# Re-paced SSD branch with a new causal-mask scheme, paired FFN gate/up evacuation with a fused last column block, and shifted mixer task delays

A Trainium2 kernel in Tile, reviewed for correctness before it was run.

## The reference

~~~python
import jax, jax.numpy as jnp
from jax import lax
import numpy as np
D_MODEL = 1024
BATCH = 1
SEQ = 256
DEPTH = 2
ATTN_HEADS = 8
ATTN_HEAD_DIM = 128
ATTN_WIDTH = ATTN_HEADS * ATTN_HEAD_DIM
MOBA_BLOCK = 256
MOBA_TOPK = 3
MOBA_QUERY_BLOCK = 32
SSM_HEADS = 16
SSM_HEAD_DIM = 64
SSM_WIDTH = SSM_HEADS * SSM_HEAD_DIM
SSM_GROUPS = 2
SSM_STATE = 128
SSM_CONV = 4
SSM_CHUNK = 128
SSM_CONV_CH = SSM_WIDTH + 2 * SSM_GROUPS * SSM_STATE
SGU_GROUPS = 8
SGU_GROUP_DIM = 128
SGU_WIDTH = SGU_GROUPS * SGU_GROUP_DIM
SGU_CHUNK = 128
N_BRANCHES = 3
FFN_HIDDEN = 2816
NORM_EPS = 1e-6
IN_SIZES = (ATTN_WIDTH, ATTN_WIDTH, ATTN_WIDTH, SSM_WIDTH, SSM_CONV_CH, SSM_HEADS,
            SGU_WIDTH, SGU_WIDTH, N_BRANCHES * D_MODEL)
IN_COLS = sum(IN_SIZES)
kernel_name = "hybrid_moba_ssd_gmlp_macaron_block"
F32 = jnp.float32
def rms_norm(x, g):
    xf = x.astype(F32)
    y = xf * lax.rsqrt(jnp.mean(xf * xf, axis=-1, keepdims=True) + NORM_EPS)
    return (y * g.astype(F32)).astype(x.dtype)
def layer_norm(x, g, b):
    xf = x.astype(F32)
    mu = jnp.mean(xf, axis=-1, keepdims=True)
    var = jnp.mean(jnp.square(xf - mu), axis=-1, keepdims=True)
    y = (xf - mu) * lax.rsqrt(var + NORM_EPS)
    return (y * g.astype(F32) + b.astype(F32)).astype(x.dtype)
def swiglu_ffn(x, w_gu, w_down):
    gate, up = jnp.split(x @ w_gu, 2, axis=-1)
    return (jax.nn.silu(gate) * up) @ w_down
def alibi_slopes(n_heads):
    return 2.0 ** (-8.0 * (jnp.arange(n_heads, dtype=F32) + 1.0) / n_heads)
def moba_attention(q, k, v):
    b_, s, h, dh = q.shape
    nb = -(-s // MOBA_BLOCK)
    sp = nb * MOBA_BLOCK
    top = min(MOBA_TOPK, nb)
    qt = (q * (dh ** -0.5)).transpose(0, 2, 1, 3)
    pad = ((0, 0), (0, 0), (0, sp - s), (0, 0))
    kt = jnp.pad(k.transpose(0, 2, 1, 3), pad)
    vt = jnp.pad(v.transpose(0, 2, 1, 3), pad)
    k_blocks = kt.reshape(b_, h, nb, MOBA_BLOCK, dh)
    v_blocks = vt.reshape(b_, h, nb, MOBA_BLOCK, dh)
    k_mean = jnp.mean(k_blocks.astype(F32), axis=3)
    slopes = alibi_slopes(h)
    b_ix = jnp.arange(b_)[:, None, None, None]
    h_ix = jnp.arange(h)[None, :, None, None]
    blk_ids = jnp.arange(nb)
    offs = jnp.arange(MOBA_BLOCK)
    qb_len = MOBA_QUERY_BLOCK
    def one_query_block(start):
        qb = lax.dynamic_slice_in_dim(qt, start, qb_len, axis=2)
        t = start + jnp.arange(qb_len)
        own = start // MOBA_BLOCK
        gate = jnp.einsum('bhqd,bhnd->bhqn', qb.astype(F32), k_mean)
        gate = jnp.where(blk_ids < own, gate, -jnp.inf)
        _, sel = lax.top_k(gate, top)
        sel_valid = jnp.arange(top) < own
        k_sel = k_blocks[b_ix, h_ix, sel]
        v_sel = v_blocks[b_ix, h_ix, sel]
        s_sel = jnp.einsum('bhqd,bhqnkd->bhqnk', qb, k_sel).astype(F32)
        dist_sel = (t[:, None, None] - (sel[..., None] * MOBA_BLOCK + offs)).astype(F32)
        s_sel = s_sel - slopes[:, None, None, None] * dist_sel
        s_sel = jnp.where(sel_valid[:, None], s_sel, -jnp.inf)
        k_own = lax.dynamic_slice_in_dim(kt, own * MOBA_BLOCK, MOBA_BLOCK, axis=2)
        v_own = lax.dynamic_slice_in_dim(vt, own * MOBA_BLOCK, MOBA_BLOCK, axis=2)
        dist_own = t[:, None] - (own * MOBA_BLOCK + offs)[None, :]
        s_own = jnp.einsum('bhqd,bhkd->bhqk', qb, k_own).astype(F32)
        s_own = jnp.where(dist_own >= 0,
                          s_own - slopes[:, None, None] * dist_own.astype(F32), -jnp.inf)
        scores = jnp.concatenate(
            [s_own, s_sel.reshape(b_, h, qb_len, top * MOBA_BLOCK)], axis=-1)
        p = jax.nn.softmax(scores, axis=-1).astype(vt.dtype)
        p_own = p[..., :MOBA_BLOCK]
        p_sel = p[..., MOBA_BLOCK:].reshape(b_, h, qb_len, top, MOBA_BLOCK)
        return (jnp.einsum('bhqk,bhkd->bhqd', p_own, v_own)
                + jnp.einsum('bhqnk,bhqnkd->bhqd', p_sel, v_sel))
    starts = jnp.arange(0, s, qb_len)
    out = lax.map(one_query_block, starts)
    return out.transpose(1, 0, 3, 2, 4).reshape(b_, s, h * dh)
def causal_depthwise_conv(x, w, b):
    k = w.shape[0]
    y = lax.conv_general_dilated(x, w[:, None, :], window_strides=(1,),
                                 padding=[(k - 1, 0)],
                                 dimension_numbers=('NWC', 'WIO', 'NWC'),
                                 feature_group_count=x.shape[-1])
    return y + b
def ssd_scan(x, dt, a, bm, cm):
    b_, s, h, p = x.shape
    g, n = bm.shape[2], bm.shape[3]
    hg = h // g
    q = SSM_CHUNK
    nc = s // q
    xc = x.astype(F32).reshape(b_, nc, q, g, hg, p)
    dtc = dt.astype(F32).reshape(b_, nc, q, g, hg)
    bc = bm.astype(F32).reshape(b_, nc, q, g, n)
    cc = cm.astype(F32).reshape(b_, nc, q, g, n)
    a_cs = jnp.cumsum(dtc * a.astype(F32).reshape(g, hg), axis=2)
    tri = jnp.tril(jnp.ones((q, q), dtype=bool))[:, :, None, None]
    seg = a_cs[:, :, :, None] - a_cs[:, :, None, :]
    decay = jnp.exp(jnp.where(tri, seg, -jnp.inf))
    cb = jnp.einsum('bcign,bcjgn->bcijg', cc, bc)
    wts = cb[..., None] * decay * dtc[:, :, None]
    y_diag = jnp.einsum('bcijgh,bcjghp->bcighp', wts, xc)
    decay_to_end = jnp.exp(a_cs[:, :, -1:] - a_cs)
    states = jnp.einsum('bcjgn,bcjgh,bcjghp->bcghpn', bc, decay_to_end * dtc, xc)
    chunk_decay = jnp.exp(a_cs[:, :, -1])
    def step(carry, inp):
        st, dec = inp
        return carry * dec[..., None, None] + st, carry
    h0 = jnp.zeros((b_, g, hg, p, n), F32)
    _, h_prev = lax.scan(step, h0, (jnp.swapaxes(states, 0, 1), jnp.swapaxes(chunk_decay, 0, 1)))
    h_prev = jnp.swapaxes(h_prev, 0, 1)
    y_off = jnp.einsum('bcign,bcghpn,bcigh->bcighp', cc, h_prev, jnp.exp(a_cs))
    return (y_diag + y_off).reshape(b_, s, h, p).astype(x.dtype)
def hybrid_mixer(xn, w_in, conv_w, conv_b, dt_bias, a_log, d_skip, ssm_norm_g,
                 sgu_ln_g, sgu_ln_b, sgu_w, sgu_b, p_attn, p_ssm, p_sgu, w_out):
    b_, s, _ = xn.shape
    split_at = np.cumsum(IN_SIZES)[:-1].tolist()
    q, k, v, z, xbc, dt_raw, u, vg, gate_raw = jnp.split(xn @ w_in, split_at, axis=-1)
    y_a = moba_attention(q.reshape(b_, s, ATTN_HEADS, ATTN_HEAD_DIM),
                         k.reshape(b_, s, ATTN_HEADS, ATTN_HEAD_DIM),
                         v.reshape(b_, s, ATTN_HEADS, ATTN_HEAD_DIM))
    xbc = jax.nn.silu(causal_depthwise_conv(xbc, conv_w, conv_b))
    xs, bm, cm = jnp.split(xbc, [SSM_WIDTH, SSM_WIDTH + SSM_GROUPS * SSM_STATE], axis=-1)
    xs = xs.reshape(b_, s, SSM_HEADS, SSM_HEAD_DIM)
    bm = bm.reshape(b_, s, SSM_GROUPS, SSM_STATE)
    cm = cm.reshape(b_, s, SSM_GROUPS, SSM_STATE)
    dt = jax.nn.softplus(dt_raw.astype(F32) + dt_bias.astype(F32))
    a = -jnp.exp(a_log.astype(F32))
    y_s = ssd_scan(xs, dt, a, bm, cm) + d_skip[:, None] * xs
    y_s = rms_norm(y_s.reshape(b_, s, SSM_WIDTH) * jax.nn.silu(z), ssm_norm_g)
    u = jax.nn.gelu(u)
    vg = layer_norm(jax.nn.gelu(vg), sgu_ln_g, sgu_ln_b)
    vg = vg.reshape(b_, s // SGU_CHUNK, SGU_CHUNK, SGU_GROUPS, SGU_GROUP_DIM)
    w_sp = jnp.tril(sgu_w)
    sv = jnp.einsum('gij,bcjgd->bcigd', w_sp, vg) + sgu_b.T[None, None, :, :, None]
    y_c = u * sv.reshape(b_, s, SGU_WIDTH)
    gates = jax.nn.sigmoid(gate_raw).reshape(b_, s, N_BRANCHES, D_MODEL)
    merged = (gates[:, :, 0] * (y_a @ p_attn)
              + gates[:, :, 1] * (y_s @ p_ssm)
              + gates[:, :, 2] * (y_c @ p_sgu))
    return merged @ w_out
def setup_inputs(seed: int = 0) -> dict:
    key = jax.random.key(seed)
    ks = jax.random.split(key, 32)
    L = DEPTH
    def nrm(k, shape, scale):
        return jax.random.normal(k, shape, F32) * scale
    def gain(k, shape):
        return 1.0 + 0.05 * jax.random.normal(k, shape, F32)
    dt0 = jnp.exp(jax.random.uniform(ks[9], (L, SSM_HEADS), F32)
                  * (jnp.log(0.1) - jnp.log(0.001)) + jnp.log(0.001))
    return {
        "x": jax.random.normal(ks[0], (BATCH, SEQ, D_MODEL), F32),
        "ffn1_pre_g": gain(ks[1], (L, D_MODEL)),
        "ffn1_w_gu": nrm(ks[2], (L, D_MODEL, 2 * FFN_HIDDEN), D_MODEL ** -0.5),
        "ffn1_w_down": nrm(ks[3], (L, FFN_HIDDEN, D_MODEL), FFN_HIDDEN ** -0.5),
        "ffn1_post_g": gain(ks[4], (L, D_MODEL)),
        "mix_pre_g": gain(ks[5], (L, D_MODEL)),
        "w_in": nrm(ks[6], (L, D_MODEL, IN_COLS), D_MODEL ** -0.5),
        "conv_w": nrm(ks[7], (L, SSM_CONV, SSM_CONV_CH), SSM_CONV ** -0.5),
        "conv_b": nrm(ks[8], (L, SSM_CONV_CH), 0.02),
        "dt_bias": dt0 + jnp.log(-jnp.expm1(-dt0)),
        "a_log": jnp.log(jax.random.uniform(ks[10], (L, SSM_HEADS), F32, 1.0, 16.0)),
        "d_skip": gain(ks[11], (L, SSM_HEADS)),
        "ssm_norm_g": gain(ks[12], (L, SSM_WIDTH)),
        "sgu_ln_g": gain(ks[13], (L, SGU_WIDTH)),
        "sgu_ln_b": nrm(ks[14], (L, SGU_WIDTH), 0.02),
        "sgu_w": nrm(ks[15], (L, SGU_GROUPS, SGU_CHUNK, SGU_CHUNK), SGU_CHUNK ** -0.5),
        "sgu_b": gain(ks[16], (L, SGU_GROUPS, SGU_CHUNK)),
        "p_attn": nrm(ks[17], (L, ATTN_WIDTH, D_MODEL), ATTN_WIDTH ** -0.5),
        "p_ssm": nrm(ks[18], (L, SSM_WIDTH, D_MODEL), SSM_WIDTH ** -0.5),
        "p_sgu": nrm(ks[19], (L, SGU_WIDTH, D_MODEL), SGU_WIDTH ** -0.5),
        "w_out": nrm(ks[20], (L, D_MODEL, D_MODEL), D_MODEL ** -0.5),
        "mix_post_g": gain(ks[21], (L, D_MODEL)),
        "ffn2_pre_g": gain(ks[22], (L, D_MODEL)),
        "ffn2_w_gu": nrm(ks[23], (L, D_MODEL, 2 * FFN_HIDDEN), D_MODEL ** -0.5),
        "ffn2_w_down": nrm(ks[24], (L, FFN_HIDDEN, D_MODEL), FFN_HIDDEN ** -0.5),
        "ffn2_post_g": gain(ks[25], (L, D_MODEL)),
    }
def reference(x, ffn1_pre_g, ffn1_w_gu, ffn1_w_down, ffn1_post_g, mix_pre_g, w_in,
              conv_w, conv_b, dt_bias, a_log, d_skip, ssm_norm_g, sgu_ln_g, sgu_ln_b,
              sgu_w, sgu_b, p_attn, p_ssm, p_sgu, w_out, mix_post_g, ffn2_pre_g,
              ffn2_w_gu, ffn2_w_down, ffn2_post_g):
    h = x
    for i in range(DEPTH):
        f1 = swiglu_ffn(rms_norm(h, ffn1_pre_g[i]), ffn1_w_gu[i], ffn1_w_down[i])
        h = h + 0.5 * rms_norm(f1, ffn1_post_g[i])
        m = hybrid_mixer(rms_norm(h, mix_pre_g[i]), w_in[i], conv_w[i], conv_b[i],
                         dt_bias[i], a_log[i], d_skip[i], ssm_norm_g[i], sgu_ln_g[i],
                         sgu_ln_b[i], sgu_w[i], sgu_b[i], p_attn[i], p_ssm[i], p_sgu[i],
                         w_out[i])
        h = h + rms_norm(m, mix_post_g[i])
        f2 = swiglu_ffn(rms_norm(h, ffn2_pre_g[i]), ffn2_w_gu[i], ffn2_w_down[i])
        h = h + 0.5 * rms_norm(f2, ffn2_post_g[i])
    return h
_drawn_inputs = setup_inputs
def setup_inputs(seed=0):
    import zlib
    import numpy as np
    out = dict(_drawn_inputs(seed))
    spreads = {}
    factors = {'conv_b': 2.718, 'sgu_ln_g': 3.265, 'sgu_ln_b': 8.0}
    for name, (base, spread) in spreads.items():
        noise = np.random.default_rng([zlib.crc32(name.encode()), seed]).standard_normal(out[name].shape)
        drawn = base * np.exp(spread * noise) if base else spread * noise
        out[name] = __import__('jax').numpy.asarray(drawn.astype(out[name].dtype))
    for name, factor in factors.items():
        out[name] = (out[name] * factor).astype(out[name].dtype)
    return out
~~~

## The kernel before

This version passed the check below.

Parts that the change does not touch are left out, as marked.

~~~python
from contextlib import ExitStack
import numpy as np
import concourse.bass as bass
import concourse.tile as tile
from concourse import mybir
from concourse._compat import with_exitstack
F32 = mybir.dt.float32
BF16 = mybir.dt.bfloat16
F32R = mybir.dt.float32r
AF = mybir.ActivationFunctionType
ALU = mybir.AluOpType
AX = mybir.AxisListType
P = 128
L = 2
S = 256
NT = S // P
D = 1024
KD = D // P
FF = 2816
KF = FF // P
NH = 8
HD = 128
SH = 16
SP = 64
SG = 2
CT = 12
EPS = 1e-6
NEG = -1e30
C_GELU = 0.7978845608028654
A_GELU = 0.044715
FCH = [512] * 5 + [256]
C_ID, C_TRI, C_MASK, C_DIST, C_FOLD, C_SEL, C_N = 0, 128, 256, 384, 640, 656, 664
G_F1, G_MX, G_F2, G_SSM, G_CW, G_CB, G_N = 0, 8, 16, 24, 32, 80, 92
RAW, SPLIT, HOLD, START, NEAR, PACE = 6, 11, 6, 2, 1, 0
B4, B2 = 12, 6
ACC, TR = 5, 3
W = {'gw': 6.5, 'tr': 0, 'parts': 0, 'sq': 1.3, 'lead': 3.9, 'sq2': 5.2, 'hh': 5.2, 'x0': 0.65, 'cv': 5.2, 'cs': 6.5, 'xs': 0, 'dt1': 2.6, 'dt2': 0, 'dt3': 5.2, 'cb': 2.6, 'w1': 1.3, 'w2': 5.2, 'ys': 3.9, 'qk': 3.9, 'vv': 0, 'qs': 0, 'ex': 0, 'p1': 10.4, 'p2': 0, 'p3': 3.9, 'ge': 0, 'ln': 10.4, 'sv': 0, 'yc': 9.1, 'mg': 3.9}
@with_exitstack
def trunk(ctx, tc, a):
    nc = tc.nc
    V, A, G, T = nc.vector, nc.scalar, nc.gpsimd, nc.tensor
    cst = ctx.enter_context(tc.tile_pool(name="cst", bufs=1))
    ring = ctx.enter_context(tc.tile_pool(name="ring", bufs=1))
    big = ctx.enter_context(tc.tile_pool(name="big", bufs=1))
    sm = ctx.enter_context(tc.tile_pool(name="sm", bufs=2))
    psum = ctx.enter_context(tc.tile_pool(name="psum", bufs=1, space=bass.MemoryType.PSUM))
    ctx.enter_context(tc.manual_schedule())
    def b4(name, shape=(P, 1024), dt=F32):
        return big.tile(list(shape), dt, name=name, tag="b4", bufs=B4)
    def b2(name, shape=(P, 512), dt=F32):
        return big.tile(list(shape), dt, name=name, tag="b2", bufs=B2)
    def acc(name):
        return psum.tile([P, 512], F32, name=name, tag="acc", bufs=ACC)
    def accs(name):
        slots = {}
        def dst(key, t):
            if (key, t) not in slots:
                slots[key, t] = acc(name)
            return slots[key, t]
        return slots, dst
    def tr(name):
        return psum.tile([P, 512], F32, name=name, tag="tr", bufs=TR)
    def small(name, n, dt=F32, bufs=2):
        return sm.tile([P, n], dt, name=name, tag=name, bufs=bufs)
    con = cst.tile([P, C_N], F32, name="con")
    par = cst.tile([P, L, G_N], F32, name="par")
    h = [cst.tile([P, D], F32, name=f"h{t}") for t in range(NT)]
    ident, tri, mask = (con[:, o:o + P] for o in (C_ID, C_TRI, C_MASK))
    alibi = [con[:, C_DIST + P:C_FOLD], con[:, C_DIST:C_FOLD]]
    hpar = cst.tile([P, L, 3, SH], F32, name="hpar")
    ones = cst.tile([P, P], F32, name="ones")
    V.memset(ones, 1.0)
    nhalf = cst.tile([P, 1], F32, name="nhalf")
    G.memset(nhalf, -0.5)
    fold = con[:2 * SH, C_FOLD:C_FOLD + SH]
    sel = cst.tile([P, 8], F32R, name="sel")
    def row(name, l, width=D):
        t = b4(f"row_{name}{l}")
        src = a[name]
        nc.sync.dma_start(t[:, :width], bass.AP(tensor=src.tensor, offset=src.offset + l * width,
                                                  ap=[[0, P], [1, width]]))
        return t
    tasks = []
    def spawn(g, wait=0):
        e = [g, wait, False]
        tasks.append(e)
        return e
    def step(e):
# ... lines 89 to 93 left out
    def tick(us):
        for e in list(tasks):
# ... lines 96 to 98 left out
            if e[1] <= 0:
                step(e)
    def finish(*es):
        for e in es:
            while not e[2]:
# ... lines 104 to 116 left out
    NB = len(blocks)
    raws, parts = {}, {}
    todo = []
    def load(i):
        if i < NB:
            raws[i] = ring.tile([P, 1024], F32, name="raw", tag="raw", bufs=RAW)
            nc.sync.dma_start(raws[i], blocks[i])
    def open_first():
        hi, lo = (ring.tile([P, 1024], F32R, name=n, tag=n, bufs=SPLIT) for n in ("whi", "wlo"))
# ... lines 126 to 133 left out
    def split(i):
        if i >= NB:
            return
        hi = ring.tile([P, 1024], F32R, name="whi", tag="whi", bufs=SPLIT)
        lo = ring.tile([P, 1024], F32R, name="wlo", tag="wlo", bufs=SPLIT)
# ... lines 139 to 158 left out
    pos = [0]
    def unit(i, t, items, xh, xl, dst):
        hi, lo = parts[i]
        for k, off, n, key, first, last in items:
# ... lines 163 to 165 left out
            T.matmul(o, xl(k, t), hi[:, off:off + n], start=False, stop=last)
    def gemm(items, xh, xl, dst, head=0, tail=0, on_done=None, ends=False):
        n = len(items)
        i0 = pos[0]
        pos[0] += n
        order = [(j, t, items[j]) for j in range(head, n - tail) for t in range(NT)]
        def by_tile(lo, hi, ends=False):
            keys = sorted({it[3] for j in range(lo, hi) for it in items[j]})
            out = []
# ... lines 175 to 193 left out
    def gemm_w(n, x, name, out):
        i0 = pos[0]
        pos[0] += n
        for j in range(n):
# ... lines 198 to 202 left out
            for k in range(KD):
# ... lines 204 to 212 left out
                if k % 4 == 3:
                    pump(1.39)
    def chunk(key, kt=KD, n=512):
        per = 1024 // n
        return [[(b * per + j, j * n, n, key, b * per + j == 0, b * per + j == kt - 1) for j in range(per)]
                for b in range(kt // per)]
    def rsqrt(ss, name, scale, eps=EPS, coef=1.0):
        ss = list(ss)
        v = small(name + "v", 1)
# ... lines 222 to 227 left out
    def sumsq(src, name):
# ... lines 229 to 231 left out
        return ss
    def halves(ps, hi, lo):
        p3 = ps.rearrange("p (k t) -> p k t", k=4)
        A.copy(hi, p3)
        V.tensor_tensor(lo, p3, hi.bitcast(F32), op=ALU.subtract)
    def to_parts(src, hi, lo, gcol=None, scale=None, cut=((0, 4), (4, 8)), gap=W["parts"], made=None):
        for k0, k1 in cut:
            m = k1 - k0
# ... lines 240 to 262 left out
    class XT:
        def __init__(self, name):
            self.hi, self.lo = {}, {}
            self.name = name
        def new(self, t):
            self.hi[t] = b4(f"{self.name}h{t}", (P, KD, P), F32R)
            self.lo[t] = b4(f"{self.name}l{t}", (P, KD, P), F32R)
# ... lines 270 to 274 left out
    class XW:
        def __init__(self):
            self.all = None
        def new(self, t):
            if self.all is None:
                self.all = big.tile([P, KD, 2 * NT, P], F32R, name="xw", tag="xw", bufs=1)
# ... lines 281 to 283 left out
        def l(self, k, t):
            return self.all[:, k, NT + t, :]
    def pre(t, x, r2, gcol, cut, made):
        yield from to_parts(h[t], *x.new(t), gcol=gcol, cut=cut, gap=2.0, made=made)
        yield W["sq"]
        r2[t] = rsqrt([sumsq(h[t], "s2")], "r2", 1.0 / D)
    class After:
        def __init__(self, slots, nxt, factor=1.0):
            self.factor = factor
            nxt = (nxt[0](), *nxt[1:])
            self.slots, self.nxt, self.ready, self.tasks = slots, nxt, set(), {}
        def __call__(self, key, t):
            self.ready.add((key, t))
            if t not in self.tasks:
                self.tasks[t] = spawn(self.run(t, *self.nxt))
        def run(self, t, grow, coef, x, r2, gcol, out):
            ss, pg = [], []
            for q in range(2):
                while (q, t) not in self.ready:
                    yield 0
                ss.append(sumsq(self.slots[q, t], "s1"))
                g = b2("pg")
                V.tensor_tensor(g, self.slots[q, t], grow[:, q * 512:q * 512 + 512], op=ALU.mult)
                pg.append(g)
                if q == 1:
                    chains[0] += 1
            r = rsqrt(ss, "r1", 1.0 / (D * self.factor ** 2), coef=coef / self.factor)
            ends = out is not None and t == NT - 1
            wide = 256 if ends else 512
            for n, o in enumerate(range(0, D, wide)):
                c, g = slice(o, o + wide), pg[o // 512][:, o % 512:o % 512 + wide]
                if ends and n == 0:
                    A.activation(g, g, AF.Copy, scale=r)
                    G.tensor_tensor(h[t][:, c], g, h[t][:, c], op=ALU.add)
                else:
                    V.scalar_tensor_tensor(h[t][:, c], g, r, h[t][:, c], op0=ALU.mult, op1=ALU.add)
                if out is not None and not ends:
                    nc.sync.dma_start(out[t * P:(t + 1) * P, c], h[t][:, c])
            if ends:
                for q, o in ((nc.sync, 256), (nc.scalar, 512), (nc.sync, 768), (nc.scalar, 0)):
                    q.dma_start(out[t * P:(t + 1) * P, o:o + 256], h[t][:, o:o + 256])
            if out is None:
                yield W["lead"]
                yield from to_parts(h[t], *x.new(t), gcol=gcol)
            chains[0] -= 1
            if out is None:
                yield W["sq2"]
                r2[t] = rsqrt([sumsq(h[t], "s2")], "r2", 1.0 / D)
    def ffn(x, r2, nxt, head=HOLD):
        hT = {}
        es = {}
        def evac(c, t, g, u, w):
            s = b2("silu")
            A.activation(s[:, :w], g[:, :w], AF.Silu, scale=r2[t])
            while u() is None:
                yield 0
            hh = b2("hh")
            V.scalar_tensor_tensor(hh[:, :w], u()[:, :w], r2[t], s[:, :w], op0=ALU.mult, op1=ALU.mult)
            yield W["hh"]
            n = w // P
            pt = tr("htr")
            for j in range(n):
                T.transpose(pt[:, j * P:(j + 1) * P], hh[:, j * P:(j + 1) * P], ident)
            if c not in hT:
                new = b4 if n > 2 else b2
                hT[c] = (new("hTh", (P, NT, n, P), F32R), new("hTl", (P, NT, n, P), F32R))
            hi, lo = (z[:, t] for z in hT[c])
            p3 = pt[:, :w].rearrange("p (k t) -> p k t", k=n)
            A.copy(hi, p3)
            V.tensor_tensor(lo, p3, hi.bitcast(F32), op=ALU.subtract)
        def gated(c, w):
            slots, dst = accs("gu")
            full = {}
            def on_done(key, t):
                if key == 0:
                    es[c, t] = spawn(evac(c, t, slots[0, t], lambda: full.get(t), w))
                else:
                    full[t] = slots[1, t]
            gemm(chunk(0, n=w) + chunk(1, n=w), x.h, x.l, dst, head=head if c == 0 else 0, on_done=on_done)
        for c, w in enumerate(FCH):
            gated(c, w)
        items = [[(k, 512 * j, 512, j, k == 0, k == KF - 1) for j in range(2)] for k in range(KF)]
        def hx(i):
            def get(k, t):
                finish(es[k // 4, t])
                return hT[k // 4][i][:, t, k % 4, :]
            return get
        slots, dst = accs("dn")
        after = After(slots, nxt)
        gemm(items, hx(0), hx(1), dst, tail=HOLD, on_done=after, ends=nxt[-1] is not None)
        return after.tasks
    def dt_weights(l):
        raw = small("dtraw", KD * SH, bufs=1)
        nc.sync.dma_start(raw, a["wdt"][l])
        yield 26.0
        w = small("dtw", KD * 2 * SH, F32R, 1).rearrange("p (k n) -> p k n", k=KD)
        r3 = raw.rearrange("p (k n) -> p k n", k=KD)
        V.tensor_copy(w[:, :, :SH], r3)
        V.tensor_tensor(w[:, :, SH:], r3, w[:, :, :SH].bitcast(F32), op=ALU.subtract)
        wdt[l] = w
    wdt = {}
    def spatial_weights(l):
        ws = b4("wsp", (P, 8, P))
        nc.sync.dma_start(ws, a["sgw"][l].rearrange("g j i -> j g i"))
        sb = b4("sgub", (P, 8, P))
        src = a["sgu_b"]
        nc.sync.dma_start(sb.rearrange("p g i -> p (g i)"),
                          bass.AP(tensor=src.tensor, offset=src.offset + l * D, ap=[[0, P], [1, D]]))
        gb = row("sgu_ln_g", l), row("sgu_ln_b", l), sb
        yield W["gw"]
        V.tensor_tensor(ws, ws, tri[:, None, :].to_broadcast([P, 8, P]), op=ALU.mult)
        wsp[l] = ws, *gb
    wsp = {}
    def mixer(l, x, r2, nxt):
        pl = par[:, l, :]
        def project(name, head=0, nch=1):
            slots, dst = accs(name)
            items = []
            for c in range(nch):
                items += chunk(c)
            gemm(items, x.h, x.l, dst, head=head)
            return [[slots[c, t] for t in range(NT)] for c in range(nch)]
        halfr = {}
        rb = {}
        def factors():
            for t in range(NT):
                halfr[t] = small("halfr", 1, bufs=4)
                G.tensor_scalar(halfr[t], r2[t], 0.5, 0.0, op0=ALU.mult, op1=ALU.add)
        def factor_rows():
            ps = tr("rb")
            for t in range(NT):
                dg = b2("diag", (P, P))
                V.tensor_scalar(dg, ident, r2[t], None, op0=ALU.mult)
                T.matmul(ps[:, t * P:(t + 1) * P], ones, dg, start=True, stop=True)
            rb[0] = small("rb", S, bufs=1)
            A.copy(rb[0], ps[:, :S])
            yield 0
        def joined(o, parts, f=1.0):
            for j in range(4):
                while j not in parts:
                    yield 0
                ps = parts.pop(j)
                A.copy(o[:, j, :], ps[:, S:])
                V.tensor_tensor(o[:, j, :], ps[:, :S], o[:, j, :], op=ALU.add)
            finish(rows[0])
            V.scalar_tensor_tensor(o, o, f, rb[0][:, None, :].to_broadcast([P, 4, S]), op0=ALU.mult, op1=ALU.mult)
        def columns(name, task, *args):
            parts = {}
            e = spawn(task(*args, parts))
            gemm_w(4, x.x, name, parts)
            return e
        xs = {}
        bc = {}
        st = {}
        def conv(c, parts):
            xc = b4("xc", (P, 4, S))
            yield from joined(xc, parts)
            o = b4("conv", (P, 4, S))
            w = lambda j, k: pl[:, G_CW + 4 * (4 * c + j) + k:G_CW + 4 * (4 * c + j) + k + 1]
            for j in range(4):
                ct = 4 * c + j
                A.activation(o[:, j, :], xc[:, j, :], AF.Identity, scale=w(j, 3),
                             bias=pl[:, G_CB + ct:G_CB + ct + 1])
            for jj in (0, 2):
                for k in range(3):
                    s = 3 - k
                    for j in (jj, jj + 1):
                        V.scalar_tensor_tensor(o[:, j, s:], xc[:, j, :S - s], w(j, k), o[:, j, s:],
                                               op0=ALU.mult, op1=ALU.add)
                yield W["cv"]
            A.activation(o, o, AF.Silu)
            yield W["cs"]
            if c < 2:
                for t in range(NT):
                    if t not in xs:
                        xs[t] = b4(f"xs{t}")
                    pt = tr("xstr")
                    for j in range(4):
                        T.transpose(pt[:, j * P:(j + 1) * P], o[:, j, t * P:(t + 1) * P], ident)
                    A.copy(xs[t][:, 512 * c:512 * c + 512], pt)
                    yield W["xs"]
            else:
                bc["T"] = o
                pt = tr("btr")
# ... lines 468 to 471 left out
        def dt_task(wdt):
# ... lines 473 to 509 left out
            dt = small("dt", n, bufs=1)
            V.scalar_tensor_tensor(dt, p, 2.0, v, op0=ALU.mult, op1=ALU.add)
            ea = small("ea", SH, bufs=1)
            A.activation(ea, hpar[:, l, 1, :], AF.Exp)
            dta = small("dta", n, bufs=1)
            d3 = lambda q: q.rearrange("p (t h) -> p t h", t=NT)
            V.scalar_tensor_tensor(d3(dta), d3(dt), -1.0, ea[:, None, :].to_broadcast([P, NT, SH]),
                                   op0=ALU.mult, op1=ALU.mult)
            dtg = small("dtg", 4 * 40, bufs=1)
            G.memset(dtg, 0.0)
            d4 = dtg.rearrange("p (j r) -> p j r", j=4)
            for o in (0, 32):
                V.tensor_copy(d4[:, :, o:o + 8], dta.rearrange("p (g j) -> p j g", j=4))
            yield W["dt3"]
            pr = tr("acsT")
            for j in range(4):
                T.matmul(pr[:40, j * P:(j + 1) * P], d4[:, j, :], tri, start=True, stop=True)
            sums = b2("acsr", (P, 512), F32R)
            G.memset(sums.bitcast(F32), 0.0)
            A.copy(sums[:40, :], pr[:40, :])
            V.tensor_tensor(sums[32:40, :], pr[32:40, :], sums[32:40, :].bitcast(F32), op=ALU.subtract)
            pa = tr("acs")
            T.matmul(pa[:, 0:n], tri, dta, start=True, stop=True)
            T.matmul(pa[:, n:n + SH], ones, dta[:, 0:SH], start=True, stop=True)
            nacs = small("nacs", n, bufs=1)
            V.tensor_scalar(nacs, pa[:, 0:n], -1.0, None, op0=ALU.mult)
            eac = small("eac", SH, bufs=1)
            A.activation(eac, pa[:, SH:n], AF.Exp)
            dec = small("dec", SH, bufs=1)
            V.tensor_tensor(dec, pa[:, n:n + SH], nacs[:, 0:SH], op=ALU.add)
            A.activation(dec, dec, AF.Exp)
            V.tensor_tensor(dec, dec, dt[:, 0:SH], op=ALU.mult)
            st.update(dt=dt, sums=sums, nacs=nacs, eac=eac, dec=dec)
        zs = {}
        def z_evac(c, ps):
            for t in range(NT):
                if t not in zs:
                    zs[t] = b4(f"zs{t}")
                A.activation(zs[t][:, 512 * c:512 * c + 512], ps[t], AF.Silu,
                             scale=r2[t])
            yield 0
        h3 = lambda q, n=SH: q.rearrange("p (h e) -> p h e", h=n)
        def ssd(ysx, rs):
            bT = lambda g, t: bc["T"][:, g, t * P:(t + 1) * P]
            cT = lambda g, t: bc["T"][:, 2 + g, t * P:(t + 1) * P]
            pc = tr("cb")
            for t in range(NT):
                for g in range(SG):
                    T.matmul(pc[:, (2 * t + g) * P:(2 * t + g + 1) * P], bT(g, t), cT(g, t), start=True, stop=True)
            cb = b2("cbt")
            A.copy(cb, pc)
            xw = b4("xw")
            V.tensor_tensor(h3(xw), h3(xs[0]), st["dec"][:, :, None].to_broadcast([P, SH, SP]), op=ALU.mult)
            yield W["cb"]
            xdt, y = {}, {}
            def scaled(t):
                y[t] = b4(f"y{t}")
                V.tensor_tensor(h3(y[t]), h3(xs[t]), hpar[:, l, 2, :, None].to_broadcast([P, SH, SP]),
                                op=ALU.mult)
                xdt[t] = xs[t]
                V.tensor_tensor(h3(xdt[t]), h3(xs[t]),
                                st["dt"][:, t * SH:(t + 1) * SH, None].to_broadcast([P, SH, SP]), op=ALU.mult)
            ws = {}
            def weights(t, q):
                pb = tr("seg")
                g = t * 4 + q
                T.matmul(pb, sel[:, g:g + 1].to_broadcast([P, P]), st["sums"], start=True, stop=True)
                w = b2("ssw", (P, 4, P))
                V.tensor_tensor(w, pb.rearrange("p (h i) -> p h i", h=4),
                                mask[:, None, :].to_broadcast([P, 4, P]), op=ALU.add)
                for j in range(4):
                    c = t * SH + q * 4 + j
                    A.activation(w[:, j, :], w[:, j, :], AF.Exp, bias=st["nacs"][:, c:c + 1])
                cc = 2 * t + q // 2
                V.tensor_tensor(w, w, cb[:, None, cc * P:(cc + 1) * P].to_broadcast([P, 4, P]), op=ALU.mult)
                ws[t, q] = w
            state = b4("state")
            for t in range(NT):
                for g in range(SG):
                    weights(t, 2 * g)
                    if g == 0:
                        scaled(t)
                    yield W["w1"]
                    weights(t, 2 * g + 1)
                    if t == 0:
                        pst = tr("state")
                        T.matmul(pst, bc["b"][:, g * P:(g + 1) * P], xw[:, 512 * g:512 * g + 512],
                                 start=True, stop=True)
                        A.copy(state[:, 512 * g:512 * g + 512], pst)
                    yield W["w2"]
                    c = slice(512 * g, 512 * g + 512)
                    py = tr("yd")
                    for q in (2 * g, 2 * g + 1):
                        for j in range(4):
                            hh = q * 4 + j
                            T.matmul(py[:, (hh - 8 * g) * SP:(hh - 8 * g + 1) * SP], ws[t, q][:, j, :],
                                     xdt[t][:, hh * SP:(hh + 1) * SP], start=True, stop=True)
                        ws.pop((t, q))
                    V.tensor_tensor(y[t][:, c], py, y[t][:, c], op=ALU.add)
                    if t == 1:
                        po = tr("yo")
                        T.matmul(po, cT(g, 1), state[:, c], start=True, stop=True)
                        tmp = b2("yo")
                        V.tensor_tensor(h3(tmp, 8), h3(po, 8),
                                        st["eac"][:, 8 * g:8 * g + 8, None].to_broadcast([P, 8, SP]), op=ALU.mult)
                        V.tensor_tensor(y[t][:, c], y[t][:, c], tmp, op=ALU.add)
                    V.tensor_tensor(y[t][:, c], y[t][:, c], zs[t][:, c], op=ALU.mult)
                rs[t] = rsqrt([sumsq(y[t], "sy")], "rs", 1.0 / D)
                yield W["ys"]
                yield from to_parts(y[t], *ysx.new(t), gcol=pl[:, G_SSM:G_SSM + 8])
        qk = {}
        def qk_evac(which, c, parts):
            qk[which, c] = b4(f"{which}T", (P, 4, S))
            yield from joined(qk[which, c], parts, float(HD) ** -0.5 if which == "q" else 1.0)
        vv = {}
        def v_evac(c, ps):
            for t in range(NT):
                if t not in vv:
                    vv[t] = b4(f"v{t}")
                A.activation(vv[t][:, 512 * c:512 * c + 512], ps[t], AF.Copy, scale=r2[t])
            yield W["vv"]
        def attention(yax, free):
            for t in range(NT):
                while t and not free:
                    yield 0
                n = (t + 1) * P
# ... lines 636 to 638 left out
                for g in range(2):
                    sc[g] = (b4 if t else b2)("sc", (P, 4, n))
                    for u in range(0, 4, per):
                        ps = tr("qk")
                        for j in range(per):
                            hh = u + j
                            T.matmul(ps[:, j * n:(j + 1) * n], qk["q", g][:, hh, t * P:(t + 1) * P],
                                     qk["k", g][:, hh, 0:n], start=True, stop=True)
                        for j in range(per):
                            hh = u + j
                            V.scalar_tensor_tensor(sc[g][:, hh, :], alibi[t], 2.0 ** -(4 * g + hh + 1),
                                                   ps[:, j * n:(j + 1) * n], op0=ALU.mult, op1=ALU.add)
# ... lines 651 to 684 left out
        def gelu_evac(store, name, c, ps):
            for t in range(NT):
# ... lines 687 to 696 left out
                yield W["ge"]
        def gelu_columns(store, c, parts):
            o = store[c] = b4("u", (P, 4, S))
            yield from joined(o, parts)
# ... lines 701 to 718 left out
        def sgu(ycx):
            ws, sb = wsp[l][0], wsp[l][3]
            for t in range(NT):
                hi, lo = ycx.new(t)
                for q in range(2):
# ... lines 724 to 733 left out
                    V.tensor_tensor(lo[:, g4, :], v, hi[:, g4, :].bitcast(F32), op=ALU.subtract)
                    yield W["sv"]
                yield W["yc"]
        merged = {}
        def gate_evac(store, c, ps, rs):
            for t in range(NT):
                g = b2("gate")
                A.activation(g, ps[t], AF.Tanh, scale=halfr[t])
                if rs is not None:
                    V.tensor_scalar(g, g, 1.0, None, op0=ALU.add)
                store[c, t] = g
            yield 0
        def merge(t, slots, ready, store, rs, then=None):
            if rs is not None:
                merged[t] = b4(f"merged{t}")
            for c in range(2):
                while (c, t) not in ready:
                    yield 0
                o = merged[t][:, 512 * c:512 * c + 512]
                p1, g = slots[c, t], store[c, t]
                if rs is not None:
                    V.scalar_tensor_tensor(o, p1, rs[t], g, op0=ALU.mult, op1=ALU.mult)
                else:
                    V.scalar_tensor_tensor(g, g, 1.0, p1, op0=ALU.add, op1=ALU.mult)
                    V.tensor_tensor(o, o, g, op=ALU.add)
            yield 0
            if then is not None:
                yield W["mg"]
                yield from to_parts(merged[t], *then.new(t))
        def branch(bx, rs, need, then=None):
            store = {}
            es = []
            for c in range(2):
                [ps] = project("gate")
                es.append(spawn(gate_evac(store, c, ps, rs)))
            finish(*need)
            finish(*es)
            slots, dst = accs("br")
            ready, out = set(), {}
            def on_done(key, t):
                ready.add((key, t))
                if t not in out:
                    out[t] = spawn(merge(t, slots, ready, store, rs, then))
            gemm(chunk(0) + chunk(1), bx.h, bx.l, dst, tail=8 if then is not None else 0, on_done=on_done)
            return out
        ysx, yax, ycx, mx = XT("ys"), XT("ya"), XT("yc"), XT("mg")
        rs = {}
        ze = [spawn(z_evac(c, ps)) for c, ps in enumerate(project("z", head=HOLD, nch=2))]
        factors()
        rows = [spawn(factor_rows(), wait=5.2)]
        dte = spawn(dt_task(wdt[l]))
        cv = [columns("xbc", conv, c) for c in range(3)]
        finish(*ze)
        at = [columns("q", qk_evac, "q", c) for c in range(2)]
        finish(*cv, dte)
        ss = spawn(ssd(ysx, rs))
        for c in range(2):
            at.append(columns("k", qk_evac, "k", c))
        for c in range(2):
            at.append(spawn(v_evac(c, project("v")[0])))
        finish(*at)
        free = []
        att = spawn(attention(yax, free))
        b0 = branch(ysx, rs, [ss])
        free.append(True)
        gl = []
        for c in range(2):
            gl.append(spawn(gelu_evac(vg, "vg", c, project("vg")[0])))
        b1 = branch(yax, None, [att, *b0.values()])
        gw = spawn(spatial_weights(l))
        finish(*gl)
        gl = [columns("u", gelu_columns, uu, 0)]
        finish(gw)
        sn = spawn(spatial_norm())
        gl.append(columns("u", gelu_columns, uu, 1))
        finish(*gl, sn)
        sg = spawn(sgu(ycx), wait=5.2)
        b2_ = branch(ycx, None, [sg, *b1.values()], then=mx)
        ready = set()
        def mh(k, t):
            if t not in ready:
                finish(b2_[t])
                ready.add(t)
            return mx.h(k, t)
        slots, dst = accs("wo")
        after = After(slots, nxt, factor=2.0)
        gemm(chunk(0) + chunk(1), mh, mx.l, dst, head=8, on_done=after)
        return after.tasks
    g1 = par[:, 0, G_F1:G_F1 + 8]
    nc.sync.dma_start(h[0][:, :256], a["x"][:P, :256])
    nc.scalar.dma_start(ident, a["con"][:, C_ID:C_ID + P])
    raws[0] = ring.tile([P, 1024], F32, name="raw", tag="raw", bufs=RAW)
    nc.sync.dma_start(raws[0][:, :512], blocks[0][:, :512])
# ... lines 827 to 839 left out
    nc.sync.dma_start(hpar, bass.AP(tensor=a["hpar"].tensor, offset=a["hpar"].offset,
                                    ap=[[0, P], [1, L * 3 * SH]]))
    idle = tr("warm")
    def warm(n):
        for _ in range(n):
# ... lines 845 to 848 left out
    made = [set(), set()]
    first = [spawn(pre(t, x, r2, g1, cuts[t], made[t]), wait=t) for t in range(NT)]
    opening = spawn(open_first())
    step(first[0])
# ... lines 853 to 858 left out
    def opened(k, t):
        while k not in made[t]:
            step(first[t])
    x = guarded(x, opened)
    for l in range(L):
        def stage(name, coef, gpre, l=l):
            nx, nr = XW(), {}
            return nx, nr, (lambda: row(name, l), coef, nx, nr, gpre, a["out"] if gpre is None else None)
        nx, nr, nxt = stage("ffn1_post_g", 0.5, par[:, l, G_MX:G_MX + 8])
        dtw = spawn(dt_weights(l))
        tail = ffn(x, r2, nxt, head=HOLD if l else START)
        finish(dtw)
        x, r2 = guarded(nx, gate_on(tail, finish)), nr
        nx, nr, nxt = stage("mix_post_g", 1.0, par[:, l, G_F2:G_F2 + 8])
        tail = mixer(l, x, r2, nxt)
        x, r2 = guarded(nx, gate_on(tail, finish)), nr
        last = l == L - 1
        nx, nr, nxt = stage("ffn2_post_g", 0.5, None if last else par[:, l + 1, G_F1:G_F1 + 8])
        tail = ffn(x, r2, nxt)
        if last:
            finish(*tail.values())
        else:
            x, r2 = guarded(nx, gate_on(tail, finish)), nr
def gate_on(tail, finish):
    seen = set()
    def wait(k, t):
        if t not in seen:
            finish(tail[t])
            seen.add(t)
    return wait
class guarded:
    def __init__(self, x, wait):
        self.x, self.wait = x, wait
    def h(self, k, t):
        self.wait(k, t)
        return self.x.h(k, t)
    def l(self, k, t):
        return self.x.l(k, t)
def _chunks(w, n=512):
    lay, k, cols = w.shape
    per = 1024 // n
    v = w.reshape(lay, k // (per * P), per, P, cols // n, n).transpose(0, 4, 1, 3, 2, 5)
    return v.reshape(lay, cols // n, k // (per * P), P, 1024)
def _gated(w):
    parts = []
    c0 = 0
    for n in FCH:
        for half in (0, FF):
            parts.append(_chunks(w[:, :, half + c0:half + c0 + n], n)[:, 0])
        c0 += n
    return np.ascontiguousarray(np.concatenate(parts, axis=1))
def _constants():
    i = np.arange(P)
    con = np.zeros((P, C_N), np.float32)
    con[:, C_ID:C_ID + P] = np.eye(P)
    con[:, C_TRI:C_TRI + P] = i[:, None] <= i[None, :]
    con[:, C_MASK:C_MASK + P] = np.where(i[:, None] <= i[None, :], 0.0, NEG)
    q, k = P + i[:, None], np.arange(S)[None, :]
    con[:, C_DIST:C_FOLD] = np.where(k <= q, k - q, NEG)
    con[:2 * SH, C_FOLD:C_FOLD + SH] = np.tile(np.eye(SH), (2, 1))
    con[:8, C_SEL:C_SEL + 8] = con[32:40, C_SEL:C_SEL + 8] = np.eye(8)
    return con
def _arrays(i):
    f = {k: np.ascontiguousarray(v, dtype=np.float32) for k, v in i.items()}
    w = f["w_in"]
    cut = np.cumsum([0, 1024, 1024, 1024, 1024, 1536, 16, 1024, 1024, 1024, 1024, 1024])
    q, k, v, z, xbc, dt, u, vg, g0, g1, g2 = (w[:, :, s:e] for s, e in zip(cut[:-1], cut[1:]))
    order = [z, (xbc,), (q,), (k,), v, g1, f["p_ssm"], vg, g0, f["p_attn"], (u,), g2, f["p_sgu"], f["w_out"]]
    mix = [(_chunks(m[0], P) if isinstance(m, tuple) else _chunks(m)).reshape(L, -1, P, 1024) for m in order]
    col = lambda m: m.reshape(L, -1, P).transpose(0, 2, 1)
    par = np.concatenate(
        [col(f["ffn1_pre_g"]), col(f["mix_pre_g"]), col(f["ffn2_pre_g"]), col(f["ssm_norm_g"]),
         f["conv_w"].reshape(L, 4, CT, P).transpose(0, 3, 2, 1).reshape(L, P, 48),
         col(f["conv_b"])], axis=2)
    return {
        "x": f["x"].reshape(S, D),
        "con": _constants(),
        "par": par.transpose(1, 0, 2),
        "hpar": np.stack([f["dt_bias"], f["a_log"], f["d_skip"]], axis=1),
        "gu1": _gated(f["ffn1_w_gu"]),
        "dn1": f["ffn1_w_down"].reshape(L, KF, P, D),
        "gu2": _gated(f["ffn2_w_gu"]),
        "dn2": f["ffn2_w_down"].reshape(L, KF, P, D),
        "mix": np.concatenate(mix, axis=1),
        "wdt": dt.reshape(L, KD, P, SH).transpose(0, 2, 1, 3).reshape(L, P, KD * SH),
        "sgw": f["sgu_w"].transpose(0, 1, 3, 2),
# ... lines 945 to 951 left out
def kernel(**inputs):
# ... lines 953 to 956 left out
    for name, v in _arrays(inputs).items():
        v = np.ascontiguousarray(v)
        arrays[f"in_{name}"] = v
        a[name] = nc.dram_tensor(f"in_{name}", v.shape, mybir.dt.from_np(v.dtype), kind="ExternalInput").ap()
    a["out"] = nc.dram_tensor("out_0", (S, D), F32, kind="ExternalOutput").ap()
# ... lines 962 to 966 left out
~~~

## The change

The change aims to shorten stalls of the tensor engine. FFN evacuation handles both row tiles in one task, and the narrow 256-column gate and up halves are packed into one 512-wide weight block. In the SSD scan the causal mask moves onto the C·B product, so each group of four heads needs one wide Exp instead of four biased ones; a clamp at zero keeps the unmasked exponent finite. Delays of the SSD steps, the factor rows and the attention start are adjusted to the new latencies.

~~~diff
--- before.py
+++ after.py
@@ -33,9 +33,9 @@
 G_F1, G_MX, G_F2, G_SSM, G_CW, G_CB, G_N = 0, 8, 16, 24, 32, 80, 92
 RAW, SPLIT, HOLD, START, NEAR, PACE = 6, 11, 6, 2, 1, 0
 B4, B2 = 12, 6
 ACC, TR = 5, 3
-W = {'gw': 6.5, 'tr': 0, 'parts': 0, 'sq': 1.3, 'lead': 3.9, 'sq2': 5.2, 'hh': 5.2, 'x0': 0.65, 'cv': 5.2, 'cs': 6.5, 'xs': 0, 'dt1': 2.6, 'dt2': 0, 'dt3': 5.2, 'cb': 2.6, 'w1': 1.3, 'w2': 5.2, 'ys': 3.9, 'qk': 3.9, 'vv': 0, 'qs': 0, 'ex': 0, 'p1': 10.4, 'p2': 0, 'p3': 3.9, 'ge': 0, 'ln': 10.4, 'sv': 0, 'yc': 9.1, 'mg': 3.9}
+W = {'gw': 6.5, 'tr': 0, 'parts': 0, 'sq': 1.3, 'lead': 3.9, 'sq2': 5.2, 'hh': 5.2, 'x0': 0.65, 'cv': 5.2, 'cs': 6.5, 'xs': 0, 'dt1': 2.6, 'dt2': 0, 'dt3': 5.2, 'cb': 2.6, 'w1': 2.6, 'w2': 6.5, 'ys': 3.9, 'qk': 3.9, 'vv': 0, 'qs': 0, 'ex': 0, 'p1': 10.4, 'p2': 0, 'p3': 3.9, 'ge': 0, 'ln': 10.4, 'sv': 0, 'yc': 9.1, 'mg': 3.9}
 @with_exitstack
 def trunk(ctx, tc, a):
     nc = tc.nc
     V, A, G, T = nc.vector, nc.scalar, nc.gpsimd, nc.tensor
@@ -331,42 +331,49 @@
                 r2[t] = rsqrt([sumsq(h[t], "s2")], "r2", 1.0 / D)
     def ffn(x, r2, nxt, head=HOLD):
         hT = {}
         es = {}
-        def evac(c, t, g, u, w):
-            s = b2("silu")
-            A.activation(s[:, :w], g[:, :w], AF.Silu, scale=r2[t])
-            while u() is None:
-                yield 0
-            hh = b2("hh")
-            V.scalar_tensor_tensor(hh[:, :w], u()[:, :w], r2[t], s[:, :w], op0=ALU.mult, op1=ALU.mult)
+        def evac(c, w, gate, up):
+            silu, hh = {}, {}
+            for t in range(NT):
+                while gate(t) is None:
+                    yield 0
+                silu[t] = b2("silu")
+                A.activation(silu[t][:, :w], gate(t), AF.Silu, scale=r2[t])
+            for t in range(NT):
+                while up(t) is None:
+                    yield 0
+                hh[t] = b2("hh")
+                V.scalar_tensor_tensor(hh[t][:, :w], up(t), r2[t], silu[t][:, :w], op0=ALU.mult, op1=ALU.mult)
             yield W["hh"]
             n = w // P
-            pt = tr("htr")
-            for j in range(n):
-                T.transpose(pt[:, j * P:(j + 1) * P], hh[:, j * P:(j + 1) * P], ident)
-            if c not in hT:
-                new = b4 if n > 2 else b2
-                hT[c] = (new("hTh", (P, NT, n, P), F32R), new("hTl", (P, NT, n, P), F32R))
-            hi, lo = (z[:, t] for z in hT[c])
-            p3 = pt[:, :w].rearrange("p (k t) -> p k t", k=n)
-            A.copy(hi, p3)
-            V.tensor_tensor(lo, p3, hi.bitcast(F32), op=ALU.subtract)
+            pt = {}
+            for t in range(NT):
+                pt[t] = tr("htr")
+                for j in range(n):
+                    T.transpose(pt[t][:, j * P:(j + 1) * P], hh[t][:, j * P:(j + 1) * P], ident)
+            new = b4 if n > 2 else b2
+            hT[c] = (new("hTh", (P, NT, n, P), F32R), new("hTl", (P, NT, n, P), F32R))
+            for t in range(NT):
+                hi, lo = (z[:, t] for z in hT[c])
+                p3 = pt[t][:, :w].rearrange("p (k t) -> p k t", k=n)
+                A.copy(hi, p3)
+                V.tensor_tensor(lo, p3, hi.bitcast(F32), op=ALU.subtract)
         def gated(c, w):
             slots, dst = accs("gu")
-            full = {}
-            def on_done(key, t):
-                if key == 0:
-                    es[c, t] = spawn(evac(c, t, slots[0, t], lambda: full.get(t), w))
-                else:
-                    full[t] = slots[1, t]
-            gemm(chunk(0, n=w) + chunk(1, n=w), x.h, x.l, dst, head=head if c == 0 else 0, on_done=on_done)
+            full = set()
+            def part(key, o):
+                return lambda t: slots[key, t][:, o:o + w] if (key, t) in full else None
+            halves_ = 2 if w == 512 else 1
+            items = [b for key in range(halves_) for b in chunk(key)]
+            es[c] = spawn(evac(c, w, part(0, 0), part(1, 0) if halves_ == 2 else part(0, w)))
+            gemm(items, x.h, x.l, dst, head=head if c == 0 else 0, on_done=lambda key, t: full.add((key, t)))
         for c, w in enumerate(FCH):
             gated(c, w)
         items = [[(k, 512 * j, 512, j, k == 0, k == KF - 1) for j in range(2)] for k in range(KF)]
         def hx(i):
             def get(k, t):
-                finish(es[k // 4, t])
+                finish(es[k // 4])
                 return hT[k // 4][i][:, t, k % 4, :]
             return get
         slots, dst = accs("dn")
         after = After(slots, nxt)
@@ -409,13 +416,16 @@
             for t in range(NT):
                 halfr[t] = small("halfr", 1, bufs=4)
                 G.tensor_scalar(halfr[t], r2[t], 0.5, 0.0, op0=ALU.mult, op1=ALU.add)
         def factor_rows():
+            dg = []
+            for t in range(NT):
+                dg.append(b2("diag", (P, P)))
+                V.tensor_scalar(dg[t], ident, r2[t], None, op0=ALU.mult)
+            yield 3.9
             ps = tr("rb")
             for t in range(NT):
-                dg = b2("diag", (P, P))
-                V.tensor_scalar(dg, ident, r2[t], None, op0=ALU.mult)
-                T.matmul(ps[:, t * P:(t + 1) * P], ones, dg, start=True, stop=True)
+                T.matmul(ps[:, t * P:(t + 1) * P], ones, dg[t], start=True, stop=True)
             rb[0] = small("rb", S, bufs=1)
             A.copy(rb[0], ps[:, :S])
             yield 0
         def joined(o, parts, f=1.0):
@@ -556,9 +566,10 @@
             for t in range(NT):
                 for g in range(SG):
                     T.matmul(pc[:, (2 * t + g) * P:(2 * t + g + 1) * P], bT(g, t), cT(g, t), start=True, stop=True)
             cb = b2("cbt")
-            A.copy(cb, pc)
+            V.tensor_tensor(cb.rearrange("p (c i) -> p c i", c=4), pc.rearrange("p (c i) -> p c i", c=4),
+                            tri[:, None, :].to_broadcast([P, 4, P]), op=ALU.mult)
             xw = b4("xw")
             V.tensor_tensor(h3(xw), h3(xs[0]), st["dec"][:, :, None].to_broadcast([P, SH, SP]), op=ALU.mult)
             yield W["cb"]
             xdt, y = {}, {}
@@ -574,13 +585,13 @@
                 pb = tr("seg")
                 g = t * 4 + q
                 T.matmul(pb, sel[:, g:g + 1].to_broadcast([P, P]), st["sums"], start=True, stop=True)
                 w = b2("ssw", (P, 4, P))
-                V.tensor_tensor(w, pb.rearrange("p (h i) -> p h i", h=4),
-                                mask[:, None, :].to_broadcast([P, 4, P]), op=ALU.add)
                 for j in range(4):
                     c = t * SH + q * 4 + j
-                    A.activation(w[:, j, :], w[:, j, :], AF.Exp, bias=st["nacs"][:, c:c + 1])
+                    V.tensor_scalar(w[:, j, :], pb[:, j * P:(j + 1) * P], st["nacs"][:, c:c + 1], 0.0,
+                                    op0=ALU.add, op1=ALU.min)
+                A.activation(w, w, AF.Exp)
                 cc = 2 * t + q // 2
                 V.tensor_tensor(w, w, cb[:, None, cc * P:(cc + 1) * P].to_broadcast([P, 4, P]), op=ALU.mult)
                 ws[t, q] = w
             state = b4("state")
@@ -589,14 +600,14 @@
                     weights(t, 2 * g)
                     if g == 0:
                         scaled(t)
                     yield W["w1"]
-                    weights(t, 2 * g + 1)
                     if t == 0:
                         pst = tr("state")
                         T.matmul(pst, bc["b"][:, g * P:(g + 1) * P], xw[:, 512 * g:512 * g + 512],
                                  start=True, stop=True)
                         A.copy(state[:, 512 * g:512 * g + 512], pst)
+                    weights(t, 2 * g + 1)
                     yield W["w2"]
                     c = slice(512 * g, 512 * g + 512)
                     py = tr("yd")
                     for q in (2 * g, 2 * g + 1):
@@ -779,9 +790,9 @@
         ysx, yax, ycx, mx = XT("ys"), XT("ya"), XT("yc"), XT("mg")
         rs = {}
         ze = [spawn(z_evac(c, ps)) for c, ps in enumerate(project("z", head=HOLD, nch=2))]
         factors()
-        rows = [spawn(factor_rows(), wait=5.2)]
+        rows = [spawn(factor_rows(), wait=1.3)]
         dte = spawn(dt_task(wdt[l]))
         cv = [columns("xbc", conv, c) for c in range(3)]
         finish(*ze)
         at = [columns("q", qk_evac, "q", c) for c in range(2)]
@@ -792,9 +803,9 @@
         for c in range(2):
             at.append(spawn(v_evac(c, project("v")[0])))
         finish(*at)
         free = []
-        att = spawn(attention(yax, free))
+        att = spawn(attention(yax, free), wait=6.5)
         b0 = branch(ysx, rs, [ss])
         free.append(True)
         gl = []
         for c in range(2):
@@ -902,10 +913,12 @@
 def _gated(w):
     parts = []
     c0 = 0
     for n in FCH:
-        for half in (0, FF):
-            parts.append(_chunks(w[:, :, half + c0:half + c0 + n], n)[:, 0])
+        halves = [w[:, :, half + c0:half + c0 + n] for half in (0, FF)]
+        if 2 * n == 512:
+            halves = [np.concatenate(halves, axis=2)]
+        parts += [_chunks(m)[:, 0] for m in halves]
         c0 += n
     return np.ascontiguousarray(np.concatenate(parts, axis=1))
 def _constants():
     i = np.arange(P)
~~~

## The check

The check is the build for the chip, then a run in the instruction-level simulator with its race detector on. The run must end, and the outputs must be finite and agree with the reference within bounds. The ways it can end:

A. it passes
B. a data race: two accesses to the same memory (SBUF, PSUM or DRAM) that nothing orders, a PSUM bank conflict among them
C. a semaphore race: a wait that different increments can meet, or an increment or clear that is not ordered with a wait and can change what the wait sees
D. deadlock or hang: instructions wait on each other for ever, whether the build finds the cycle, the simulator stops, or the run times out
E. NaN or inf turns up in an output or on the way
F. wrong values: finite, but they differ from the reference by more than the check allows
G. a read of memory that was never written or still holds another tile's data, or an access out of bounds
H. the build refuses the kernel: no space, an operand or instruction that the hardware rules do not allow, or a check of the builder such as low-precision accumulation
I. the chip stops the program with an error

## The review, before the run

**FFN weights and shapes.** `_gated` joins the two 256-column halves when `2 * n == 512`. That gives four 1024-wide blocks, the same count as before. `chunk(0)` then yields gate in columns 0:256 and up in 256:512, matching `part(0, 0)` and `part(0, w)`. Safe.

**FFN buffers.**
- `b2`: two `silu` and two `hh` tiles, then two `hh` plus `hTh`/`hTl` for the last chunk, within 6.
- `tr`: `pt[0]` and `pt[1]` take 2 of 3.
- `acc`: the last chunk now needs 2 banks instead of 4, and both are read before the down projection needs its fourth.
- `finish(es[k // 4])` runs only after every gated gemm is issued, so no polling loop can spin. Safe.

**SSD numerics.** `dta` is never positive, so for j<=i the exponent is at most 0 and `op1=ALU.min` with 0.0 trims only rounding. For j>i it gives exp(0)=1 times a `cb` entry that `tri` has zeroed. There is no inf times zero. The layout [j, i] of `pc` matches `tri`, and all four blocks of `pc` are written. Only one tensor input comes from PSUM. Safe.

**Factor rows.** Two `diag` tiles are held over 3.9 us. `joined` still calls `finish(rows[0])` before reading `rb[0]`. Safe.

**`b4` slots (B4 = 12) against the slower SSD.** This place deserves the least trust. `w1` and `w2` grow by 1.3 each, so each of the four groups takes 9.1 us instead of 6.5. What runs beside it is unchanged: k is 2×8 pumps of 1.39, then v is 8 units per column half at about 1.3. `v_evac(0)` therefore steps at about tick 25 after `ss = spawn(ssd(ysx, rs))`.

Ticks for the new SSD, with waits rounded up to whole ticks:
- cb at 1; weights(0,0) at 3 and (0,1) at 5; (0,2) at 10 and (0,3) at 12.
- y(0) complete at 17; `to_parts` from 20.
- weights(1,0) at about 22 and (1,1) at about 24; (1,2) at about 29 and (1,3) at about 31; last y at about 36.

Before the change, weights(1,3) landed at about tick 24, just ahead of `v_evac(0)`.

Live `b4` tiles at tick 25 are:
- q0, q1, k0, k1, since attention has not started;
- `xs1`, `y1`, `zs1`, `state` and `bc["T"]`, all needed by the group t=1, g=1;
- the hi and lo tiles of `ysx` for t=0, held until branch b0.

That is 11. `vv[0]` takes the twelfth slot and `vv[1]` needs a thirteenth.

The write of `vv[1]` is `A.activation(vv[t][...], ps[t], AF.Copy, ...)`, so ScalarE waits for a slot. The earliest releases (`xs1`, `zs1`, `state`, `bc["T"]`) follow the last `yd`/`yo` matmuls. Those need `ws[1,2]` and `ws[1,3]`, whose `A.activation(w, w, AF.Exp)` now stands behind the blocked copy on the same queue.

Under `tc.manual_schedule()` with program order kept per engine, this closes a cycle. The Trainium skill's page "PSUM — Partial Sum Buffer" calls the ScalarE queue strict FIFO, so nothing overtakes the copy on the chip either. The old order had the same 13 tiles, but both Exps were already issued, so ScalarE only stalled.

The cycle vanishes only if the scheduler may move the Exps ahead of the copy. The omitted bodies of `step`, `pump` and `to_parts` shift ticks slightly, but the SSD needs at least 36.4 us of waits to reach weights(1,3) against about 34 us to `v_evac(0)`.

**Attention `wait=6.5`.** It starts at about tick 37, after the last y. This keeps its `b2` score tiles clear of the SSD tiles but does nothing for the v tiles. It also moves attention closer to the gate and merge tiles of b0.

**Races, semaphores and PSUM.** Tile generates the synchronization. `state` now precedes the second `seg` in `tr`, and each is consumed within its step. Nothing suspicious.

Chances: A 0.40, B 0.01, C 0.01, D 0.52, E 0.01, F 0.02, G 0.01, H 0.02, I 0.00.

Forecast: D

## The result

The version deadlocked.

~~~text
DeadlockException: Deadlock detected!
Tile v1_2952 (needed by I-2953, InstActivation from kernel.py::640) is waiting for a slot of tag 'b4' of pool 'big' (bufs=12); all of that tag's slots are held by conv_2295, kT_2558, kT_2685, qT_2321, qT_2442, state_2584, v0_2950, xs1_2259, y1_2907, ysh0_2860, ysl0_2861, zs1_1841.
Tile raw_2965 (needed by I-2966, InstDMACopy from kernel.py::123) is waiting for a slot of tag 'raw' (without tag= or offset=, a tile's tag is its name) of pool 'ring' (bufs=6); all of that tag's slots are held by raw_2782, raw_2808, raw_2846, raw_2875, raw_2914, raw_2941.
Tile seg_3040 (needed by I-3041, InstMatmult from kernel.py::587) is waiting for a slot of tag 'tr' of pool 'psum' (bufs=3); all of that tag's slots are held by seg_3013, yd_2997, yo_3007.
If the tiles on a line above must be live at the same time, raise bufs= for their tag or give some of them another tag.
  line 975, in kernel: with tile.TileContext(nc) as tc:
~~~

## The repair

A later version passed the same check. Against the failing version:

~~~diff
--- before.py
+++ after.py
@@ -28,19 +28,19 @@
 NEG = -1e30
 C_GELU = 0.7978845608028654
 A_GELU = 0.044715
 FCH = [512] * 5 + [256]
 C_ID, C_TRI, C_MASK, C_DIST, C_FOLD, C_SEL, C_N = 0, 128, 256, 384, 640, 656, 664
 G_F1, G_MX, G_F2, G_SSM, G_CW, G_CB, G_N = 0, 8, 16, 24, 32, 80, 92
 RAW, SPLIT, HOLD, START, NEAR, PACE = 6, 11, 6, 2, 1, 0
 B4, B2 = 12, 6
 ACC, TR = 5, 3
-W = {'gw': 6.5, 'tr': 0, 'parts': 0, 'sq': 1.3, 'lead': 3.9, 'sq2': 5.2, 'hh': 5.2, 'x0': 0.65, 'cv': 5.2, 'cs': 6.5, 'xs': 0, 'dt1': 2.6, 'dt2': 0, 'dt3': 5.2, 'cb': 2.6, 'w1': 2.6, 'w2': 6.5, 'ys': 3.9, 'qk': 3.9, 'vv': 0, 'qs': 0, 'ex': 0, 'p1': 10.4, 'p2': 0, 'p3': 3.9, 'ge': 0, 'ln': 10.4, 'sv': 0, 'yc': 9.1, 'mg': 3.9}
+W = {'gw': 6.5, 'tr': 0, 'parts': 0, 'sq': 1.3, 'lead': 3.9, 'sq2': 5.2, 'hh': 5.2, 'x0': 0.65, 'cv': 5.2, 'cs': 6.5, 'xs': 0, 'dt1': 2.6, 'dt2': 0, 'dt3': 5.2, 'cb': 2.6, 'w1': 1.3, 'w2': 5.2, 'ys': 3.9, 'qk': 3.9, 'vv': 0, 'qs': 0, 'ex': 0, 'p1': 10.4, 'p2': 0, 'p3': 3.9, 'ge': 0, 'ln': 10.4, 'sv': 0, 'yc': 9.1, 'mg': 3.9}
 @with_exitstack
 def trunk(ctx, tc, a):
     nc = tc.nc
     V, A, G, T = nc.vector, nc.scalar, nc.gpsimd, nc.tensor
     cst = ctx.enter_context(tc.tile_pool(name="cst", bufs=1))
     ring = ctx.enter_context(tc.tile_pool(name="ring", bufs=1))
     big = ctx.enter_context(tc.tile_pool(name="big", bufs=1))
     sm = ctx.enter_context(tc.tile_pool(name="sm", bufs=2))
     psum = ctx.enter_context(tc.tile_pool(name="psum", bufs=1, space=bass.MemoryType.PSUM))
~~~

## Why

**The fault.** The change raises `'w1'` from 1.3 to 2.6 and `'w2'` from 5.2 to 6.5. These delays decide where the SSD task's instructions fall among the rest of the program. The last SSD group was thereby written after the first v evacuation.

**Code order.** The twelve holders of `b4` were first written before `v1_2952`. The waiter is the first write of `v1_2952`, the line `A.activation(vv[t][:, 512 * c:512 * c + 512], ps[t], AF.Copy, scale=r2[t])`. `v0_2950` and `v1_2952` are the two trips of `for t in range(NT)` in `v_evac` for the first column half. The last reads of all twelve holders come later in code:
- `qT`, `kT` and `v0` are read by attention, spawned only after `finish(*at)`.
- `ysh0` and `ysl0` are read by `branch(ysx, rs, [ss])`.
- `xs1`, `zs1`, `state`, `conv` and `y1` are read by the SSD group t=1, g=1 or after it.

**Why the SSD tail is later.** `tr("yo")` exists only for t=1. Two `seg` tiles, 3013 and 3040, follow `yo_3007`. After the g=1 `yo` of a layer no `seg` follows in that layer. So `yd_2997` and `yo_3007` belong to t=1, g=0, and the two `seg` tiles are `weights(1, 2)` and `weights(1, 3)`. All of them are numbered after 2952.

**The cycle.**
- ScalarE stands at the v1 copy and needs a thirteenth `b4` slot.
- The first holders that could be freed need the g=1 matmuls. Those need `ws[1,2]` and `ws[1,3]`, whose `A.activation(w, w, AF.Exp)` is later on ScalarE.
- So the copy waits for a release that depends on instructions behind it in its own queue.

**The other two lines are consequences.** `seg_3013`, `yd_2997` and `yo_3007` are read only by Vector instructions, so Vector had stopped before them. TensorE then stopped at `seg_3040` with all 3 `tr` slots taken. The `raw` line shows weight blocks no longer being consumed. Which instruction stopped Vector is not shown. A weight split that reads a ScalarE result is a candidate, but lines 139 to 158 are left out.

**The repair.** Its only changed line is `W`, restoring `'w1': 1.3` and `'w2': 5.2`. `weights(1, 3)` comes after four `w1` and three `w2` waits, so the waits before it are 7 × 1.3 = 9.1 us shorter. The last `yd` comes after four of each, and the waits before it are 10.4 us shorter. By the review's tick count `weights(1, 3)` then lands just ahead of the v copy; the pass shows that the copy's wait no longer closes on itself.

This removes the deadlock rather than hiding it, if under `tc.manual_schedule()` each engine runs in the order of emission, as the deadlock suggests. It adds no slot, however. If the same 13 tiles are still wanted at once, only the pacing keeps the order safe, and the margin is not shown.

A repair that adds slots is the one the tool names: one more `b4` slot, say, or another tag for the v tiles. That is not run, and whether one slot is enough and whether SBUF has room for it are not shown.

**Not sufficient.** These stay in the passing version: the paired FFN `evac`, `_gated`, `factor_rows` with `wait=1.3`, the `tri` mask on `cb`, the clamped single Exp, the moved `state` matmul, and attention's `wait=6.5`. Together, with the old delays, they do not close the cycle. Whether the new delays alone would deadlock the earlier kernel is not run.

## On a chip

The build stops, so no program reaches the chip. If the same order ran there it would hang: the skill page "PSUM — Partial Sum Buffer" calls the ScalarE queue strict FIFO, so the Exps could not overtake the copy that waits for them. That is reasoning from the page and the code; no chip run is shown.

## The review in hindsight

The review named the fault and the letter. The deciding step was the count of live `b4` tiles at the v evacuation, taken together with code order: 11 tiles, then "`vv[0]` takes the twelfth slot and `vv[1]` needs a thirteenth". The tool's list of holders is that list, tile for tile. It also placed `weights(1, 2)` and `weights(1, 3)` after the copy, and the numbers 3013 and 3040 against 2952 confirm it.

One consequence it did not foresee. Its PSUM sentence, "each is consumed within its step", is about `state` and the second `seg`, and is right for the code order. In the build Vector had stopped, and `seg_3013`, `yd_2997` and `yo_3007` filled all three `tr` slots, so TensorE also stopped, at the `seg` that feeds the Exp of `weights(1, 3)`. This does not alter the cycle.

The claim that in the old order "ScalarE only stalled" was not shown by any run. The passing repair fits it, but does not show that the same 13 tiles are still wanted at once.

## What to carry to other kernels

When a change alters delays in a hand-paced schedule, treat it as a change of instruction order. At each first write into a full tag, list the live tiles and find the last read or write of each. If every release depends on an instruction behind the waiting one in the same engine's queue, and that queue keeps program order, the build deadlocks. Restoring the pacing can cure it, but adds no slot, so the count must be repeated at the next change of delays.
